# Hybrid transformer trunk: attention, pooling, convolution, cross-attention and MLP layers

A Trainium2 kernel in Tile, and a series of changes to it. Each change is traced through the code, then its result is given.

The kernel keeps activations transposed as [128, 1024] tiles and splits most fp32 operands of its products into a high and a low part, so such a product takes three matmuls on the PE into PSUM. Python loops unroll everything: differential attention units interleaved with a `fill` generator of projections, then cross-attention, MLP and convolution layers with residuals kept in DRAM. Activation and Vector evacuate PSUM and make the splits, GpSimd does the `pow` of each norm and some memsets, and the DMA queues move weights and residual tiles. Most SBUF tiles share tag `A` with 44 slots, while PSUM has tags `g`, `b` and `f` with two slots each. Tracked reads and writes of tiles generate all semaphores, and a tile's slot returns when its last reader is done.

## The inputs

The reference program's inputs, by name, type and shape:

~~~text
x: float32 [1, 1024, 1024]
mem: float32 [1, 256, 1024]
rel_bias: float32 [32, 4]
mem_norm_g: float32 [1024]
norm_mix_g: float32 [2, 1024]
norm_xattn_g: float32 [2, 1024]
norm_mlp_g: float32 [2, 1024]
final_norm_g: float32 [1024]
ab_w_in: float32 [1, 1024, 2048]
ab_w_out: float32 [1, 1024, 1024]
lambda_q1: float32 [1, 64]
lambda_k1: float32 [1, 64]
lambda_q2: float32 [1, 64]
lambda_k2: float32 [1, 64]
subln_g: float32 [1, 128]
pool_w: float32 [1, 4, 128, 128]
pool_scale: float32 [1, 512]
conv_w_in: float32 [1, 1024, 3072]
conv_w: float32 [1, 3, 1024]
conv_w_out: float32 [1, 1024, 1024]
xattn_wq: float32 [2, 1024, 1024]
xattn_wkv: float32 [2, 1024, 2048]
xattn_wo: float32 [2, 1024, 1024]
mlp_w1: float32 [2, 1024, 4096]
mlp_w2: float32 [2, 4096, 1024]
~~~

## The kernel

This version passes the check below. Parts that the changes do not touch are left out, as marked.

~~~python
import math
from contextlib import ExitStack
import numpy as np
import concourse.bass as bass
import concourse.tile as tile
from concourse import mybir
from concourse._compat import with_exitstack
from concourse.masks import make_identity
F32 = mybir.dt.float32
F32R = mybir.dt.float32r
AF = mybir.ActivationFunctionType
ALU = mybir.AluOpType
AX = mybir.AxisListType
P = 128
D = 1024
S = 1024
KT = D // P
M = 256
H = 512
EPS = 1e-6
NEG = -1.0e30
LAMBDA_INIT = 0.8 - 0.6 * math.exp(0.0)
NSLOT = 44
WR = 4
RATE = 1.9
YGAP = 6
GROUPS = (3, 2, 1, 0)
IN_ORDER = {mybir.EngineType.PE, mybir.EngineType.Activation, mybir.EngineType.DVE}
G_MIX, G_X, G_MLP, G_FIN, G_MEM = (0, 8), (16, 24), (32, 40), 48, 56
C_CONV, C_PSC, C_SUB = 64, 88, 92
NVEC = 93
@with_exitstack
def hybrid_trunk(ctx: ExitStack, tc: tile.TileContext, xT, memT, vecs, lams, rel, onehot, negrow, invcnt,
                 w_qk0, w_in, w_out, pool_w, conv_in, conv_out, wq, wkv, wo, w1, w2, out):
    nc = tc.nc
    cp = ctx.enter_context(tc.tile_pool(name="cp", bufs=1))
    sb = ctx.enter_context(tc.tile_pool(name="sb", bufs=1))
    small = ctx.enter_context(tc.tile_pool(name="small", bufs=8))
    pp = ctx.enter_context(tc.tile_pool(name="pp", bufs=2, space=bass.MemoryType.PSUM))
    dp = ctx.enter_context(tc.tile_pool(name="dp", bufs=1, space=bass.MemoryType.DRAM))
    def slot(name, dt=F32, shape=(P, S)):
        return sb.tile(list(shape), dt, tag="A", bufs=NSLOT, name=name)
    def pair(name, shape=(P, S)):
        return slot(f"{name}h", F32R, shape), slot(f"{name}l", F32R, shape)
    def psg(name, shape=(P, S)):
        return pp.tile(list(shape), F32, tag="g", bufs=2, name=name)
    def psb(name, shape=(P, H), tag="b"):
        return pp.tile(list(shape), F32, tag=tag, bufs=2, name=name)
    def f32(t):
        return t.bitcast(F32)
    def half(h):
        return slice(h * H, (h + 1) * H)
    def cut(hi, lo, src, scale=None):
        if scale is None:
            nc.scalar.activation(hi, src, AF.Copy)
            nc.vector.tensor_sub(lo, src, f32(hi))
        else:
            nc.scalar.activation(hi, src, AF.Copy, scale=scale)
            nc.vector.scalar_tensor_tensor(lo, src, scale, f32(hi), op0=ALU.mult, op1=ALU.subtract)
    FLAT = (P, KT, P)
# ... lines 61 to 80 left out
    def w_load():
        while state["loaded"] < len(order):
# ... lines 83 to 87 left out
            for i, src in enumerate(srcs):
                raw = sb.tile(list(shape), F32, tag="wr", bufs=WR, name=f"wr{u}_{i}")
# ... lines 90 to 93 left out
    def w_cut():
        u, g = state["unit"], state["group"]
        if u >= len(order):
            return
        shape = list(order[u][0])
        raw = raws[u]
        hi = sb.tile(shape, F32R, tag="wh", bufs=2, name=f"wh{u}_{g}")
        lo = sb.tile(shape, F32R, tag="wl", bufs=2, name=f"wl{u}_{g}")
        done = False
        if len(raw) == 1:
            cut(hi, lo, raw[0])
            done = True
        else:
            a, b = raw[0], raw[1]
            if g == 0 and u in tails:
                t = sb.tile(shape, F32, tag="wt", bufs=1, name=f"wt{u}")
                raw.append(t)
                nc.vector.tensor_add(t[:, 4:], b[:, :4], b[:, 4:])
                nc.vector.tensor_sub(t[:, :4], b[:, :4], a[:, :4])
                nc.vector.tensor_sub(b[:, :4], a[:, :4], t[:, 4:])
                cut(hi, lo, a)
                nc.vector.tensor_add(a[:, 4:], a[:, 4:], b[:, :4])
            elif u in tails:
                if g < 3:
                    cut(hi, lo, raw[g])
                else:
                    cut(hi[:, :4], lo[:, :4], a[:, 4:])
                    done = True
            elif g == 0:
                t = sb.tile(shape, F32, tag="wt", bufs=1, name=f"wt{u}")
                raw.append(t)
                nc.vector.tensor_add(t[:, 4:], b[:, :4], b[:, 4:])
                nc.vector.tensor_sub(t[:, :4], a[:, :4], t[:, 4:])
                cut(hi, lo, a)
                nc.vector.tensor_sub(a[:, :4], b[:, :4], a[:, :4])
                nc.vector.tensor_add(a[:, 4:], a[:, 4:], t[:, :4])
            elif g == 1:
                cut(hi, lo, raw[2])
            elif g == 2:
                cut(hi, lo, a)
            else:
                cut(hi[:, :4], lo[:, :4], b[:, 4:])
                done = True
        cuts.append((hi, lo))
        state["group"] += 1
        if done:
            state["held"] -= min(len(raw), 2)
            state["unit"] += 1
            state["group"] = 0
            w_load()
# ... lines 144 to 149 left out
        def __init__(self):
            self.t = {}
        def part(self, k, i, h):
            return self.t[k][i][:, half(h)]
    class Halves(Act):
        def put(self, name, k, src):
            t = [slot(f"{name}{k}_{h}", F32R) for h in range(2)]
            self.t[k] = t
            for h in range(2):
                cut(t[h][:, :H], t[h][:, H:], src[:, half(h)])
        def part(self, k, i, h):
            return self.t[k][h][:, i * H : (i + 1) * H]
    def steps(outs, w, act, k, ks=KT):
        hi, lo = w
        for wt, i in ((hi, 0), (hi, 1), (lo, 0)):
            for h, ps in outs:
                nc.tensor.matmul(ps, wt[:, k, :], act.part(k, i, h),
                                 start=(k == 0 and wt is hi and i == 0), stop=(k == ks - 1 and wt is lo))
    def gemm(act, name, hooks=None):
        w = w_next()
        ps = psg(name)
        for k in range(KT):
            if hooks and k in hooks:
                hooks[k]()
            steps([(h, ps[:, half(h)]) for h in range(2)], w, act, k)
        return ps
    def gemm_halves(act, name, evac):
        w = w_next()
        for h in range(2):
            ps = psb(f"{name}_{h}", tag="f")
            for k in range(KT):
                steps([(h, ps)], w, act, k)
                yield
            evac(ps, h)
    SPLIT = ((0, 0, 0, True), (0, 1, 1, True), (1, 0, 0, False), (1, 1, 2, True), (2, 0, 0, False), (2, 1, 2, False),
             (3, 0, 0, False))
    ADDS = ([(0, 0)], [(0, 0)], [(0, 1)], [(1, 1)], [(1, 1)], [(0, 1)], [(1, 0)])
    TAIL = ((0, 0, 0, True), (0, 1, 1, True), (1, 0, 0, False), (3, 0, 1, True), (2, 0, 0, False), (1, 1, 2, True),
            (2, 1, 0, True))
    TAIL_ADDS = ([(0, 0)], [(0, 0)], [(0, 1)], [(1, 0)], [(1, 0), (1, 1)], [(1, 1), (0, 1)], [(0, 1)])
    class Split:
        def __init__(self, name):
            self.name, self.g = name, {}
        def group(self, g, j, raw):
            nm = f"{self.name}_{g}_{j}"
            if g < 3:
                self.g[g, j] = pair(nm)
                cut(*self.g[g, j], raw)
            else:
                t = slot(nm, F32R)
                self.g[g, j] = t[:, :H], t[:, H:]
                cut(*self.g[g, j], raw)
        def part(self, g, s, j, i):
            return self.g[g, j][i][:, s * H : (s + 1) * H]
    def combine(r0, r1, t, t4):
        nc.vector.tensor_sub(t[:, H:], r1[:, :H], r0[:, :H])
        nc.vector.tensor_sub(t[:, :H], t[:, H:], r1[:, H:])
        nc.vector.tensor_sub(r1[:, :H], r1[:, :H], r1[:, H:])
        nc.vector.tensor_add(t4, r0[:, H:], t[:, :H])
    def split_gemm(act, name, evac, hooks=None, first=False, tail=False):
        x, yz = psb(f"{name}_x", tag="f"), psg(f"{name}_yz")
        banks = x, yz[:, :H], yz[:, H:]
        ws, seen = [], set()
        nk = KT // 2
        def steps_of(i, ks):
            g, s, b, new = (TAIL if tail else SPLIT)[i]
            w = ws[i // 2]
            for j in ks:
                for n, (a, c) in enumerate(((0, 0), (0, 1), (1, 0))):
                    nc.tensor.matmul(banks[b], w[a][:, 4 * (i % 2) + j, :], act.part(g, s, j, c),
                                     start=(new and j == 0 and n == 0), stop=(j == nk - 1 and n == 2),
                                     skip_group_check=True)
        def out(i):
            with tc.high_priority():
                for n, h in (TAIL_ADDS if tail else ADDS)[i]:
                    evac(n, h, banks[(TAIL if tail else SPLIT)[i][2]], (n, h) not in seen)
                    seen.add((n, h))
        for i in range(7):
            if i % 2 == 0:
                ws.append(w_next())
            for fn in (hooks or {}).get(i, ()):
                fn()
            if first and i < 4:
                if i % 2 == 1:
                    early, late = ((0, 1), (0, 1)) if i == 1 else ((3, 2), (2, 3))
                    for q in early:
                        steps_of(q, range(nk - 1))
                    for q in late:
                        steps_of(q, range(nk - 1, nk))
                        out(q)
            else:
                steps_of(i, range(nk))
                out(i)
    def merged(*hooks):
        return {i: [f for h in hooks for f in h.get(i, ())] for i in range(7)}
    class Norm:
        def __init__(self, name, d=D):
            self.name, self.d, self.acc, self.rps = name, d, {}, {}
            self.ms = small.tile([P, KT], F32, tag="ms", name=f"{name}_ms")
            self.rcol = small.tile([P, KT], F32, tag="rcol", name=f"{name}_rcol")
            self.rbc = None
        def add(self, src, h=None):
            cs = slice(0, S) if h is None else half(h)
            if None not in self.acc:
                self.acc[None] = slot(f"{self.name}_acc")
                nc.scalar.activation(self.acc[None], src, AF.Square)
            else:
                acc, sq = self.acc[None], slot(f"{self.name}_sq")
                nc.scalar.activation(sq[:, cs], src, AF.Square)
                nc.vector.tensor_add(acc[:, cs], acc[:, cs], sq[:, cs])
        def stage1(self, halves=(0, 1)):
            for h in halves:
                acc = self.acc[None]
                ps = psb(f"{self.name}_n{h}", (P, 4, P))
                for i in range(4):
                    c = (4 * h + i) * P
                    nc.tensor.transpose(ps[:, i, :], acc[:, c : c + P], ident)
                nc.vector.tensor_reduce(self.ms[:, 4 * h : 4 * h + 4], ps, axis=AX.X, op=ALU.add)
            cs = slice(4 * halves[0], 4 * halves[-1] + 4)
            nc.vector.tensor_scalar(self.ms[:, cs], self.ms[:, cs], 1.0 / self.d, EPS, op0=ALU.mult, op1=ALU.add)
            nc.gpsimd.tensor_tensor(self.rcol[:, cs], self.ms[:, cs], mhalf[:, cs], op=ALU.pow)
        def stage2(self, halves=(0, 1)):
            if self.rbc is None:
                self.rbc = slot(f"{self.name}_rbc")
            for h in halves:
                ps = psb(f"{self.name}_b{h}", (P, 4, P))
                for i in range(4):
                    j = 4 * h + i
                    nc.tensor.transpose(ps[:, i, :], self.rcol[:, j : j + 1].to_broadcast([P, P]), ident)
                self.rps[h] = ps.rearrange("p a b -> p (a b)")
                nc.scalar.activation(self.rbc[:, half(h)], self.rps[h], AF.Copy)
    ident = cp.tile([P, P], F32, name="ident")
    make_identity(nc, ident)
    mhalf = cp.tile([P, KT], F32, name="mhalf")
    nc.gpsimd.memset(mhalf, -0.5)
    vec = cp.tile([P, NVEC], F32, name="vec")
    warm = cp.tile([P, KT], F32, name="warm")
    nc.scalar.activation(warm, mhalf, AF.Exp)
    def col(c):
        return vec[:, c : c + 1]
    toep = cp.tile([P, 4, 256], F32, name="toep")
    def bias_tile(h):
        bps = psb(f"bps{h}")
        brow = slot(f"brow{h}")
        nc.tensor.matmul(bps[:, :384], relt[:, h : h + 1].to_broadcast([P, P]), oneh[:, :384],
                         start=True, stop=True)
        nc.vector.tensor_add(brow[:, :384], bps[:, :384], oneh[:, 512:896])
        scr = dp.tile([P, 383], F32, name=f"scr{h}")
# ... lines 298 to 301 left out
    X = Act()
# ... lines 303 to 307 left out
    relt = cp.tile([P, 4], F32, name="relt")
    oneh = slot("oneh")
    lt = cp.tile([P, 4, 64], F32, name="lt")
    icnt = cp.tile([P, 4, 16], F32, name="icnt")
# ... lines 312 to 344 left out
    lp = cp.tile([P, 2, 64], F32, name="lp")
    nc.vector.tensor_mul(lp, lt[:, 0:4:2, :], lt[:, 1:4:2, :])
    ls = cp.tile([P, 2], F32, name="ls")
    nc.vector.tensor_reduce(ls, lp, axis=AX.X, op=ALU.add)
    nc.scalar.activation(ls, ls, AF.Exp)
    nlam = cp.tile([P, 1], F32, name="nlam")
    nc.vector.tensor_sub(nlam, ls[:, 1:2], ls[:, 0:1])
    nc.vector.tensor_scalar_add(nlam, nlam, -LAMBDA_INIT)
    sub_g = cp.tile([P, 1], F32, name="sub_g")
    nc.vector.tensor_scalar_mul(sub_g, col(C_SUB), 1.0 - LAMBDA_INIT)
    def scaled_half(ps, h, scale):
        t = slot("e")[:, :H]
        if scale:
# ... lines 358 to 361 left out
    def cut_half(t2, h, t):
        cut(t2[0][:, half(h)], t2[1][:, half(h)], t)
    def q_evac(t2, scale):
        return lambda ps, h: cut_half(t2, h, scaled_half(ps, h, scale))
    def v_evac(t2):
# ... lines 367 to 373 left out
    def heads(h):
        return pair(f"q{h}"), pair(f"k{h}"), pair(f"v{h}", (P, KT, P))
    def evacs(qkv):
        return q_evac(qkv[0], 0.125), q_evac(qkv[1], None), v_evac(qkv[2])
    qkv = {0: heads(0)}
    def fill_v0():
# ... lines 380 to 393 left out
        for e in ready:
            v_evac(qkv[0][2])(*e)
    def fill_qkv(h):
        qkv[h] = heads(h)
        for i, ev in enumerate(evacs(qkv[h])):
            yield from gemm_halves(X, f"qkv{h}_{i}", ev)
# ... lines 400 to 403 left out
    y_t, wait = {}, []
    def soon(n, fn):
        wait.append([n, fn])
    def tock():
        for e in list(wait):
# ... lines 409 to 412 left out
    def fill_u(g):
        w = 2 << g
        nm = f"u{g}"
        u = slot(f"{nm}_u")
        def ev(ps, h):
            nc.vector.tensor_mul(u[:, half(h)], ps, n0.rbc[:, half(h)])
        yield from gemm_halves(X, nm, ev)
        cur = {0: u}
        pc = {}
        def level(lvl):
            sh = 1 << lvl
            nxt = slot(f"{nm}_s{lvl}")
            nc.vector.tensor_add(nxt[:, sh:], cur[lvl][:, sh:], cur[lvl][:, : S - sh])
            nc.scalar.activation(nxt[:, :sh], cur[lvl][:, :sh], AF.Copy)
            cur[lvl + 1] = nxt
        def window():
            c, pl = cur[g + 1], slot(f"{nm}_p")
            nc.vector.tensor_mul(c[:, : w - 1], c[:, : w - 1], icnt[:, g, : w - 1])
            nc.vector.scalar_tensor_tensor(pl, c, 1.0 / w, u, op0=ALU.mult, op1=ALU.subtract)
            pc[0], pc[1] = pair(f"{nm}_p")
            cut(pc[0], pc[1], pl)
            soon(8, tail)
        def tail():
            y = slot(f"y{g}")
            y_t[g] = y
            for h in range(2):
                ps2 = psb(f"{nm}_ps2_{h}")
                for n, (a, b) in enumerate(((0, 0), (0, 1), (1, 0))):
                    nc.tensor.matmul(ps2, pw[a][:, g, :], pc[b][:, half(h)], start=(n == 0), stop=(n == 2))
                nc.scalar.activation(y[:, half(h)], ps2, AF.Copy, scale=col(C_PSC + g))
        for lvl in range(g + 1):
            soon(4 + 6 * lvl, lambda lvl=lvl: level(lvl))
        soon(4 + 6 * (g + 1), window)
    o_t = {}
    def attention():
        units = [(h, qi) for h in range(4) for qi in range(KT)]
        st = {}
        def qk(u):
            h, qi = units[u]
            q, k, _ = qkv[h]
            L = (qi + 1) * P
            nm = f"s{h}_{qi}"
            st[u] = dict(negm=small.tile([P, 2], F32, tag="negm", name=f"{nm}_negm"),
                         den=small.tile([P, 2], F32, tag="den", name=f"{nm}_den"),
# ... lines 457 to 469 left out
        def soft(u, m):
            h, qi = units[u]
            L = (qi + 1) * P
# ... lines 473 to 479 left out
        def mix(u):
            h, qi = units[u]
            L = (qi + 1) * P
            s = st[u]
            pr = s["pr"]
            rden = small.tile([P, 2], F32, tag="rden", name=f"rden{u}")
# ... lines 486 to 491 left out
        def turn(u):
            h, qi = units[u]
            p, j = qi // 2, qi % 2
            cs = slice(j * P, (j + 1) * P)
            if j == 0:
                at[h, p] = [pair(f"at{h}_{p}_{g}", (P, 4, 256)) for g in range(p // 2 + 1)]
            a = at[h, p]
            for g in range(len(a)):
                n = min(4, qi + 1 - 4 * g)
                if n <= 0:
                    continue
                tp = psb(f"tp{u}_{g}", (P, 4, P))
                for i in range(n):
                    ki = 4 * g + i
                    nc.tensor.transpose(tp[:, i, :], st[u]["pr"][0][:, ki * P : (ki + 1) * P], ident)
                cut(a[g][0][:, :n, cs], a[g][1][:, :n, cs], tp[:, :n, :])
            if j == 0:
                kz = qi + 1
                for i in range(2):
                    nc.gpsimd.memset(f32(a[kz // 4][i][:, kz % 4, cs]), 0.0)
            del st[u]
        def pv(h, p):
            if p == 0:
                o_t[h] = slot(f"o{h}")
            a, v = at.pop((h, p)), qkv[h][2]
            po = psb(f"po{h}_{p}")
            last = 2 * p + 1
            for ki in range(last + 1):
                for n, (i, j) in enumerate(((0, 0), (0, 1), (1, 0))):
                    nc.tensor.matmul(po[:, :256], v[i][:, ki, :], a[ki // 4][j][:, ki % 4, :],
                                     start=(ki == 0 and n == 0), stop=(ki == last and n == 2))
            nc.scalar.activation(o_t[h][:, p * 256 : (p + 1) * 256], po[:, :256], AF.Copy)
        pend = []
        def later(n, fn):
            pend.append([n, fn])
        def tick():
            for e in list(pend):
# ... lines 529 to 535 left out
            def fin():
                sn.stage2()
                nc.vector.scalar_tensor_tensor(o_t[h], o_t[h], sub_g, sn.rbc, op0=ALU.mult, op1=ALU.mult)
            def mid():
                sn.stage1()
                later(2, fin)
            later(1, mid)
        def pv_last(h):
            pv(h, 3)
            sub_ln(h)
        def cost(u):
            return 1.0 + 5.0 * (units[u][1] + 1) / KT
# ... lines 548 to 573 left out
    def mem_load():
        mem["raw"] = [slot(f"mem{i}", F32, (P, 4, M)) for i in range(2)]
        for i in range(2):
            nc.sync.dma_start(mem["raw"][i], memT[i])
    def mem_parts():
        mh = mem["raw"]
        acc = slot("macc", F32, (P, 2, M))
        x = [pair(f"mem{i}", (P, 4, M)) for i in range(2)]
        mem["x"] = [x[0][0], x[1][0]], [x[0][1], x[1][1]]
        def squares(i):
            msq = slot(f"msq{i}", F32, (P, 4, M))
            nc.scalar.activation(msq, mh[i], AF.Square)
            nc.vector.tensor_reduce(acc[:, i, :], msq.rearrange("p k m -> p m k"), axis=AX.X, op=ALU.add)
        def parts(k):
            i, kk = k // 4, k % 4
            cut(x[i][0][:, kk, :], x[i][1][:, kk, :], mh[i][:, kk, :], col(G_MEM + k))
        def rms():
            nc.vector.tensor_add(acc[:, 0, :], acc[:, 0, :], acc[:, 1, :])
            ps = psb("mnps", (P, 4, P))
            for i in range(2):
                nc.tensor.transpose(ps[:, i, :], acc[:, 0, i * P : (i + 1) * P], ident)
            ms = small.tile([P, KT], F32, tag="ms", name="mms")
            nc.vector.tensor_reduce(ms[:, :2], ps[:, :2, :], axis=AX.X, op=ALU.add)
            nc.vector.tensor_scalar(ms[:, :2], ms[:, :2], 1.0 / D, EPS, op0=ALU.mult, op1=ALU.add)
            mem["r"] = cp.tile([P, 2], F32, name="rm")
            nc.gpsimd.tensor_tensor(mem["r"], ms[:, :2], mhalf[:, :2], op=ALU.pow)
        for k in range(KT):
            soon(4 + k, lambda k=k: parts(k))
        for i in range(2):
            soon(13 + 2 * i, lambda i=i: squares(i))
        soon(18, rms)
    kvd = {}
    def fill_kv(l):
        pend = []
        for c in range(4):
            nm = f"kv{l}_{c}"
            ps = [psb(f"{nm}_ps{mt}", tag="f") for mt in range(2)]
            for kp in range(4):
                w = w_next()
                for kk in range(2):
                    k = 2 * kp + kk
                    for mt in range(2):
                        for n, (i, j) in enumerate(((0, 0), (0, 1), (1, 0))):
                            nc.tensor.matmul(ps[mt], mem["x"][i][k // 4][:, k % 4, mt * P : (mt + 1) * P],
                                             w[j][:, kk, :],
                                             start=(k == 0 and n == 0), stop=(k == KT - 1 and n == 2))
                        yield
                if kp == 0:
                    for fn in pend:
                        fn()
                    pend = []
            d = dp.tile([P, S], F32, name=f"{nm}_d")
            kvd[l, c] = d
            t = slot(f"{nm}_t", F32, (P, 2, H))
            for mt in range(2):
                nc.scalar.activation(t[:, mt, :], ps[mt], AF.Copy, scale=mem["r"][:, mt : mt + 1])
            if c < 2:
                def fin(nm=nm, t=t, d=d):
                    t2 = slot(f"{nm}_t2", F32, (P, 4, M))
                    for jj in range(2):
                        tp = psb(f"{nm}_tp{jj}", (P, 2, M))
                        for j in range(2):
                            for mt in range(2):
                                nc.tensor.transpose(tp[:, j, mt * P : (mt + 1) * P],
                                                    t[:, mt, (2 * jj + j) * P : (2 * jj + j + 1) * P], ident)
                        nc.scalar.activation(t2[:, 2 * jj : 2 * jj + 2, :], tp, AF.Copy)
                    nc.scalar.dma_start(d, t2.rearrange("p a b -> p (a b)"))
                pend.append(fin)
            else:
                nc.scalar.dma_start(d, t.rearrange("p a b -> p (a b)"))
    def chain():
        for h in range(1, 4):
            yield from fill_u(GROUPS[h - 1])
            if h == 3:
                mem_load()
            yield from fill_qkv(h)
        mem_parts()
        yield from fill_u(GROUPS[3])
        yield from fill_kv(0)
    fill = chain()
    done = 0
    def run_fill(n):
        nonlocal done
        for _ in range(n):
            if next(fill, "end") == "end":
                return False
            tock()
            done += 1
# ... lines 662 to 675 left out
    Y = Halves()
# ... lines 677 to 681 left out
    def h_load(n, name):
        t = slot(f"{name}h{n}")
        nc.sync.dma_start(t, hd[n])
        return t
    def h_store(n, t, name):
        hd[n] = dp.tile([P, S], F32, name=f"{name}hd{n}")
        nc.scalar.dma_start(hd[n], t)
    def operand(nx, n, t, g_col, name):
        nx.t[n] = pair(f"{name}_x{n}")
        cut(*nx.t[n], t, col(g_col + n))
    def residual(act, g_col, name, split=False):
        nx, nn = (Split(f"{name}_x") if split else Act()), Norm(name)
        ahead = [h_load(0, name), h_load(1, name)]
        r = [None, None]
        for n in range(KT):
            t = ahead.pop(0)
            if n + 2 < KT:
                ahead.append(h_load(n + 2, name))
            if split and n % 2 == 0:
                r = [slot(f"{name}_r{n}_{h}") for h in range(2)]
            j = n // 2
            def scaled(h):
                nc.scalar.activation(r[h][:, half(n % 2)], t[:, half(h)], AF.Copy, scale=col(g_col + n))
            if split and n == KT - 1:
                w, ps = w_next(), psg(f"{name}_{n}")
                for h in range(2):
                    for k in range(KT):
                        steps([(h, ps[:, half(h)])], w, act, k)
                    nc.vector.tensor_add(t[:, half(h)], t[:, half(h)], ps[:, half(h)])
                    scaled(h)
                    if h == 0:
                        nx.group(0, j, r[0])
                        nn.add(t[:, half(h)], h)
                    else:
                        w_cut()
            else:
                ps = gemm(act, f"{name}_{n}")
                nc.vector.tensor_add(t, t, ps)
                if split:
                    for h in range(2):
                        scaled(h)
                    if n % 2 == 1:
                        nx.group(0, j, r[0])
                else:
                    operand(nx, n, t, g_col, name)
                nn.add(t)
            if split and n % 2 == 1:
                tt, t4 = (slot(f"{name}_t{i}_{j}") for i in range(2))
                combine(r[0], r[1], tt, t4[:, :H])
                nx.group(1, j, tt)
                if n < KT - 1:
                    nx.group(2, j, r[1])
                    nx.group(3, j, t4[:, :H])
            if split and n == KT - 1:
                nx.late = {2: [lambda: nx.group(2, j, r[1])], 3: [lambda: nn.add(t[:, half(1)], 1)],
                           4: [lambda: nx.group(3, j, t4[:, :H]), lambda: h_store(n, t, name)]}
            else:
                h_store(n, t, name)
        return nx, nn
    X, nrm = residual(Y, G_X[0], "X1", split=True)
    def cross(l, X, nrm, g_next, name):
        kvp = {}
        def kv_get(c):
            for cc, sh in ((c, (P, 4, M)), (2 + c, (P, 2, H))):
                t = slot(f"{name}kv{cc}", F32, sh)
                nc.sync.dma_start(t.rearrange("p a b -> p (a b)"), kvd[l, cc])
                kvp[cc] = pair(f"{name}kv{cc}", sh)
                nc.scalar.activation(kvp[cc][0], t, AF.Copy)
                nc.vector.tensor_sub(kvp[cc][1], t, f32(kvp[cc][0]))
        rc = small.tile([P, KT], F32, tag="rc16", name=f"{name}_rc16")
        Q = Act()
        def query(p, hooks):
            r = [slot(f"{name}q{p}_r{n}") for n in range(2)]
            for n in range(2):
                Q.t[2 * p + n] = pair(f"{name}q{2 * p + n}")
            def evac(n, h, ps, new):
                q, d = [x[:, half(h)] for x in Q.t[2 * p + n]], r[n][:, half(h)]
                if (n, h) == (1, 0):
                    cut(*q, ps)
                elif new:
                    nc.scalar.activation(d, ps, AF.Copy)
                else:
                    nc.vector.tensor_add(d, d, ps)
                    if (n, h) == (1, 1):
                        cut(*q, d)
                    elif h == 1:
                        cut(*Q.t[2 * p], r[0])
            split_gemm(X, f"{name}q{p}", evac, hooks, first=(p == 0))
        def divide():
            nc.vector.tensor_scalar_mul(rc, nrm.rcol, 1.0 / 16.0)
        units = [(h, th) for h in range(4) for th in range(2)]
        st, O = {}, {}
        class OA:
            def part(self, k, i, h):
                return O[k // 2, h][i][:, k % 2, :]
        def score(u):
            h, th = units[u]
            nm = f"{name}s{u}"
            Kp = kvp[h // 2]
            ps = psg(nm, (P, 4, M))
            for i in range(4):
                ti = 4 * th + i
                for d in range(2):
                    for n, (a, b) in enumerate(((0, 0), (0, 1), (1, 0))):
                        nc.tensor.matmul(ps[:, i, :], Q.t[2 * h + d][a][:, ti * P : (ti + 1) * P],
                                         Kp[b][:, 2 * (h % 2) + d, :],
                                         start=(d == 0 and n == 0), stop=(d == 1 and n == 2))
            mx = small.tile([P, 4], F32, tag="mx", name=f"{nm}_mx")
            nc.vector.tensor_reduce(mx, ps, axis=AX.X, op=ALU.max, negate=True)
            nc.vector.tensor_mul(mx, mx, rc[:, 4 * th : 4 * th + 4])
            den = small.tile([P, 4], F32, tag="den4", name=f"{nm}_den")
            pr = slot(f"{nm}_p", F32, (P, 4, M))
            for i in range(4):
                nc.scalar.activation(pr[:, i, :], ps[:, i, :], AF.Exp, bias=mx[:, i : i + 1],
                                     scale=rc[:, 4 * th + i : 4 * th + i + 1], accum_out=den[:, i : i + 1])
            st[u] = pr, den
        def norm_p(u):
            pr, den = st[u]
            rd = small.tile([P, 4], F32, tag="rd4", name=f"{name}rd{u}")
            nc.vector.reciprocal(rd, den)
            for i in range(4):
                nc.vector.tensor_scalar_mul(pr[:, i, :], pr[:, i, :], rd[:, i : i + 1])
        def turn(u):
            pr, _ = st[u]
            pt = pair(f"{name}pt{u}", (P, 2, H))
            for mb in range(2):
                tp = psb(f"{name}tp{u}_{mb}")
                for i in range(4):
                    nc.tensor.transpose(tp[:, i * P : (i + 1) * P], pr[:, i, mb * P : (mb + 1) * P], ident)
                cut(pt[0][:, mb, :], pt[1][:, mb, :], tp)
            st[u] = pt
        def pv(u):
            h, th = units[u]
            pt, Vp = st.pop(u), kvp[2 + h // 2]
            O[h, th] = pair(f"{name}o{u}", (P, 2, H))
            for d in range(2):
                po = psb(f"{name}po{u}_{d}", tag="f")
                c0 = (h % 2) * 256 + d * P
                for mb in range(2):
                    for n, (i, j) in enumerate(((0, 0), (0, 1), (1, 0))):
                        nc.tensor.matmul(po, Vp[i][:, mb, c0 : c0 + P], pt[j][:, mb, :],
                                         start=(mb == 0 and n == 0), stop=(mb == 1 and n == 2))
                cut(O[h, th][0][:, d, :], O[h, th][1][:, d, :], po)
        n = len(units)
        for p, hooks in enumerate((merged(X.late, {5: [nrm.stage1]}), {1: [divide]}, {},
                                   {2: [lambda: kv_get(0)], 4: [lambda: kv_get(1)], 6: [lambda: score(0)]})):
            query(p, hooks)
        norm_p(0)
        for u in range(n + 1):
            if u + 1 < n:
                score(u + 1)
            if u >= 1:
                pv(u - 1)
            if u < n:
                turn(u)
            if u + 1 < n:
                norm_p(u + 1)
        return residual(OA(), g_next, f"{name}o", split=True)
    def with_norm(nrm):
        return [{5: nrm.stage1}, {1: nrm.stage2}]
    def mlp(l, X, nrm, g_next, name):
        gd = {}
        b0 = lambda: nrm.rbc[:, :H].unsqueeze(1).to_broadcast([P, 2, H])
        b1 = lambda: nrm.rbc[:, H:].unsqueeze(1).to_broadcast([P, 2, H])
        def squares(t, b):
            v = t.rearrange("p (a b) -> p a b", a=2)
            nc.vector.scalar_tensor_tensor(v, v, 0.0, b(), op0=ALU.max, op1=ALU.mult)
            nc.scalar.activation(t, t, AF.Square)
        def up(p, hooks):
            nm = f"{name}a{p}"
            r = [slot(f"{nm}_r{h}") for h in range(2)]
            def evac(n, h, ps, new):
                d = r[h][:, n * H : (n + 1) * H]
                if new and (n, h) != (1, 0):
                    nc.scalar.activation(d, ps, AF.Copy)
                elif new:
                    nc.vector.tensor_copy(d, ps)
                else:
                    nc.vector.tensor_add(d, d, ps)
            split_gemm(X, nm, evac, hooks, first=(p == 0))
            x = []
            def sums():
                x.extend(slot(f"{nm}_t{i}") for i in range(2))
                combine(r[0], r[1], x[0], x[1][:, :H])
            def store():
                gd[p] = [dp.tile([P, S if g < 3 else H], F32, name=f"{nm}_d{g}") for g in range(4)]
# ... lines 868 to 870 left out
        A = [Split(f"{name}A{c}") for c in range(4)]
# ... lines 872 to 880 left out
            def run():
                for j in js:
                    A[c].group(g, j, raw.pop((c, g, j)))
# ... lines 884 to 902 left out
        for c in range(4):
            for p in range(KT // 2):
                t, ahead = ahead, []
                tail = fin and c == 3 and p == KT // 2 - 1
                def look():
                    q = (c, p + 1) if p < KT // 2 - 1 else (c + 1, 0)
                    if q[0] < 4:
                        ahead.extend(h_load(2 * q[1] + i, f"{name}b{q[0]}") for i in range(2))
                def squares_of(n, h):
                    return lambda: nn.add(t[n][:, half(h)], h)
                def evac(n, h, ps, new):
                    d = t[n][:, half(h)]
                    nc.vector.tensor_add(d, d, ps)
                todo = [rest, {1: [look]}]
                if p == 0:
                    todo.append(prepare(c, 0))
                elif c < 3:
                    todo.append(prepare(c + 1, KT // 2 - p))
                if c == 0 and p < 2:
                    todo.append(late[p])
                if tail:
                    todo.append({3: [squares_of(0, 0)], 5: [squares_of(1, 0)], 6: [squares_of(1, 1), lambda: nn.stage1((0,))]})
                split_gemm(A[c], f"{name}b{c}_{p}", evac, merged(*todo), tail=tail)
                def keep(t=t, p=p, c=c):
                    for i in range(2):
                        h_store(2 * p + i, t[i], f"{name}b{c}")
                def done(i, t=t, p=p):
                    def run():
                        n = 2 * p + i
                        if fin:
                            hd[n] = t[i]
                        else:
                            operand(nx, n, t[i], g_next, f"{name}b")
                        nn.add(t[i])
                    return run
                if c < 3:
                    rest = {2: [keep]}
                elif tail:
                    hd.update({2 * p + i: t[i] for i in range(2)})
                    squares_of(0, 1)()
                    rest = {}
                else:
                    rest = {1: [done(0)], 2: [done(1)], 4: [] if fin else [keep]}
        for fns in merged(rest).values():
            for fn in fns:
                fn()
        return nx, nn
    def conv_mixer(X, nrm, g_next, name):
        hooks = with_norm(nrm)
        Y = Halves()
        for j in range(KT):
            nm = f"{name}{j}"
            psc = gemm(X, f"{nm}c", hooks.pop(0) if hooks else None)
            cg, z = slot(f"{nm}_cg"), slot(f"{nm}_z")
            if nrm.rbc is not None:
                nc.vector.tensor_mul(cg, psc, nrm.rbc)
            psx = gemm(X, f"{nm}x", hooks.pop(0) if hooks else None)
            if j == 0:
                nc.vector.tensor_mul(cg, psc, nrm.rbc)
            nc.vector.tensor_mul(z, psx, nrm.rbc)
            nc.vector.tensor_mul(z, z, cg)
            y = slot(f"{nm}_y")
            nc.scalar.activation(y, z, AF.Copy, scale=col(C_CONV + 16 + j))
            nc.vector.scalar_tensor_tensor(y[:, 1:], z[:, : S - 1], col(C_CONV + 8 + j), y[:, 1:],
                                           op0=ALU.mult, op1=ALU.add)
            nc.vector.scalar_tensor_tensor(y[:, 2:], z[:, : S - 2], col(C_CONV + j), y[:, 2:],
                                           op0=ALU.mult, op1=ALU.add)
            nc.vector.tensor_mul(y, y, nrm.rbc)
            psb_ = gemm(X, f"{nm}b")
            nc.vector.tensor_mul(y, y, psb_)
            Y.put(f"{nm}g", j, y)
        return residual(Y, g_next, f"{name}o", split=True)
    X, nrm = cross(0, X, nrm, G_MLP[0], "c0")
    X, nrm = mlp(0, X, nrm, G_MIX[1], "m0")
    X, nrm = conv_mixer(X, nrm, G_X[1], "cv")
    X, nrm = cross(1, X, nrm, G_MLP[1], "c1")
    _, fn = mlp(1, X, nrm, None, "m1")
    SHARED = (4, 5)
    def scaled_out(k, h):
        f = hd[k][:, half(h)]
        if k in SHARED:
            nc.gpsimd.tensor_mul(f, f, fn.rbc[:, half(h)])
        else:
            nc.vector.scalar_tensor_tensor(f, f, col(G_FIN + k), fn.rps[h], op0=ALU.mult, op1=ALU.mult)
        (nc.sync if k % 2 else nc.scalar).dma_start(out[k][:, half(h)], f)
    for k in SHARED:
        nc.scalar.activation(hd[k], hd[k], AF.Copy, scale=col(G_FIN + k))
    fn.stage2((0,))
    for k in (4, 0, 1, 2):
        scaled_out(k, 0)
    fn.stage1((1,))
    for k in (3, 6, 7, 5):
        scaled_out(k, 0)
    fn.stage2((1,))
    for k in (4, 0, 1, 2, 5, 3, 6, 7):
        scaled_out(k, 1)
def _layout(inp):
    a = {n: np.asarray(v) for n, v in inp.items()}
    def tiles(w):
        k, n = w.shape[-2:]
        v = w.reshape(w.shape[:-2] + (k // P, P, n // P, P))
        return np.moveaxis(v, (-2, -3, -4), (-4, -3, -2))
    def cols(v):
        return v.reshape(-1, P).T
    g = {}
    g["xT"] = a["x"][0].T.reshape(KT, P, S)
    g["memT"] = a["mem"][0].T.reshape(2, 4, P, M).transpose(0, 2, 1, 3)
    g["vecs"] = np.concatenate(
        [cols(a["norm_mix_g"]), cols(a["norm_xattn_g"]), cols(a["norm_mlp_g"]), cols(a["final_norm_g"]),
         cols(a["mem_norm_g"]), cols(a["conv_w"]), cols(a["pool_scale"]), cols(a["subln_g"])], axis=1)
    g["lams"] = np.stack([a["lambda_q1"][0], a["lambda_k1"][0], a["lambda_q2"][0], a["lambda_k2"][0]])[None]
    g["rel"] = np.concatenate([a["rel_bias"], np.zeros((P - 32, 4), np.float32)])
    n = np.arange(256)
    big = 16 + (np.log(np.maximum(n, 1).astype(np.float32) / 16) / math.log(8.0) * 16).astype(np.int32)
    bucket = np.where(n < 16, n, np.minimum(big, 31))
    oh = np.zeros((P, 384), np.float32)
    j = np.arange(256)
    oh[bucket[255 - j], j] += 1.0
    oh[31, j] -= 1.0
    g["onehot"] = oh
    ng = np.zeros((1, 384), np.float32)
    ng[0, 256:] = NEG
    g["negrow"] = ng
    ic = np.zeros((1, 4, 16), np.float32)
    for i in range(4):
        w = 2 << i
        ic[0, i, : w - 1] = w / np.arange(1, w, dtype=np.float32)
    g["invcnt"] = ic
    g["w_qk0"] = np.concatenate([a["ab_w_in"][0][:, i * H : i * H + P] for i in range(2)], axis=1).reshape(KT, P, 256)
    g["w_in"] = tiles(a["ab_w_in"][0])
    g["w_out"] = tiles(a["ab_w_out"][0])
    g["pool_w"] = a["pool_w"][0].transpose(1, 0, 2)
    g["conv_in"] = tiles(a["conv_w_in"][0])
    g["conv_out"] = tiles(a["conv_w_out"][0])
    g["wkv"] = a["xattn_wkv"].reshape(2, 4, 2, P, 4, H).transpose(0, 4, 1, 3, 2, 5)
    g["wo"] = tiles(a["xattn_wo"])
    halves = [0, 2, 4, 6, 1, 3, 5, 7]
    g["wq"] = tiles(a["xattn_wq"])[..., halves, :]
    g["w1"] = tiles(a["mlp_w1"])[..., halves, :]
    g["w2"] = tiles(a["mlp_w2"].reshape(2, 4, D, D))[..., halves, :]
    names = ("xT memT vecs lams rel onehot negrow invcnt w_qk0 w_in w_out pool_w conv_in conv_out "
             "wq wkv wo w1 w2").split()
    return {n: np.ascontiguousarray(g[n]) for n in names}
def kernel(**inputs):
# ... lines 1047 to 1050 left out
    for name, a in _layout(inputs).items():
        arrays[f"in_{name}_dram"] = a
        args.append(nc.dram_tensor(f"in_{name}_dram", a.shape, mybir.dt.from_np(a.dtype), kind="ExternalInput").ap())
    args.append(nc.dram_tensor("out_0_dram", (KT, P, S), F32, kind="ExternalOutput").ap())
# ... lines 1055 to 1060 left out
~~~

## The check

Each version is built for the chip and then run in the instruction-level simulator with its race detector on. The run must end, and the outputs must be finite and agree with the reference within bounds. A version can fail by a data race (a PSUM bank conflict among them), a semaphore race, a deadlock, NaN or inf, wrong values, a read of memory that it has not written, or a refusal by the build. The simulator fills memory that was never written with NaN and refuses most reads of bytes that still belong to an earlier tile. Tile gives a tile its slot at its first write; tiles of one tag take their slots in the order in which the code first writes them, while other ready work may be reordered; a deadlock over slots is found when the kernel is built.

## Change 1, to the kernel above

~~~diff
--- before.py
+++ after.py
@@ -248,7 +248,7 @@
             self.ms = small.tile([P, KT], F32, tag="ms", name=f"{name}_ms")
             self.rcol = small.tile([P, KT], F32, tag="rcol", name=f"{name}_rcol")
             self.rbc = None
-        def add(self, src, h=None):
+        def add(self, src, h=None, last=False):
             cs = slice(0, S) if h is None else half(h)
             if None not in self.acc:
                 self.acc[None] = slot(f"{self.name}_acc")
@@ -256,7 +256,7 @@
             else:
                 acc, sq = self.acc[None], slot(f"{self.name}_sq")
                 nc.scalar.activation(sq[:, cs], src, AF.Square)
-                nc.vector.tensor_add(acc[:, cs], acc[:, cs], sq[:, cs])
+                (nc.vector if last else nc.gpsimd).tensor_add(acc[:, cs], acc[:, cs], sq[:, cs])
         def stage1(self, halves=(0, 1)):
             for h in halves:
                 acc = self.acc[None]
~~~

`Norm.add` gains a `last` flag, and its addition of `sq` into `acc` is issued on GpSimd unless that flag is set, which no caller yet does. Two things are to be checked: whether every GpSimd addition into `acc` is complete before `stage1` transposes it, and whether the `_sq` tiles of tag `A` are released so that later first writes get slots without a circular wait.

`Norm.add` squares `src` into a fresh `_sq` tile on the Activation engine, and the next line updates `acc[:, cs]` in place. Both operands are fp32 tiles in SBUF, which GpSimd can reach. `stage1` reads `acc` through `nc.tensor.transpose`, a tracked read after write, so the PE waits on the addition's semaphore. The Trainium skill's page GPSIMD Engine Reference states that an instruction completes only when all eight cores are done and their writes have landed in SBUF. In `cross` the last half is added at hook 3 of `X.late`, and `stage1` stands at hook 5. The transposes therefore see every addition.

A split `residual` writes `acc` at n = 0 and then eight `_sq` tiles: six for n = 1 to 6 and two halves for n = 7. The one reader of each is the addition on the following line, which first-writes nothing. The printed GpSimd `pow` and zero memset take no new tag `A` slot either. A later first write that takes the slot of a `_sq` tile thus waits on an earlier addition that itself needs no slot, so the change closes no circle.

Verdict: it passes the check.

Result: the version passed the check.

## Change 2, to the kernel above

~~~diff
--- before.py
+++ after.py
@@ -505,10 +505,6 @@
                     ki = 4 * g + i
                     nc.tensor.transpose(tp[:, i, :], st[u]["pr"][0][:, ki * P : (ki + 1) * P], ident)
                 cut(a[g][0][:, :n, cs], a[g][1][:, :n, cs], tp[:, :n, :])
-            if j == 0:
-                kz = qi + 1
-                for i in range(2):
-                    nc.gpsimd.memset(f32(a[kz // 4][i][:, kz % 4, cs]), 0.0)
             del st[u]
         def pv(h, p):
             if p == 0:
@@ -741,28 +737,39 @@
     X, nrm = residual(Y, G_X[0], "X1", split=True)
     def cross(l, X, nrm, g_next, name):
         kvp = {}
-        def kv_get(c):
-            for cc, sh in ((c, (P, 4, M)), (2 + c, (P, 2, H))):
-                t = slot(f"{name}kv{cc}", F32, sh)
-                nc.sync.dma_start(t.rearrange("p a b -> p (a b)"), kvd[l, cc])
-                kvp[cc] = pair(f"{name}kv{cc}", sh)
-                nc.scalar.activation(kvp[cc][0], t, AF.Copy)
-                nc.vector.tensor_sub(kvp[cc][1], t, f32(kvp[cc][0]))
+        def kv_load(cc):
+            sh = (P, 4, M) if cc < 2 else (P, 2, H)
+            t = slot(f"{name}kv{cc}", F32, sh)
+            nc.sync.dma_start(t.rearrange("p a b -> p (a b)"), kvd[l, cc])
+            kvp[cc] = t
+        def kv_cut(cc):
+            t = kvp[cc]
+            kvp[cc] = pair(f"{name}kv{cc}", (P, 4, M) if cc < 2 else (P, 2, H))
+            cut(*kvp[cc], t)
         rc = small.tile([P, KT], F32, tag="rc16", name=f"{name}_rc16")
-        Q = Act()
+        Q, kept = Act(), {}
+        def q_cut(n):
+            Q.t[n] = pair(f"{name}q{n}")
+            cut(*Q.t[n], kept[n])
         def query(p, hooks):
             r = [slot(f"{name}q{p}_r{n}") for n in range(2)]
-            for n in range(2):
+            last = p == KT // 2 - 1
+            if last:
+                kept.update({2 * p + n: r[n] for n in range(2)})
+            for n in range(0 if last else 2):
                 Q.t[2 * p + n] = pair(f"{name}q{2 * p + n}")
             def evac(n, h, ps, new):
-                q, d = [x[:, half(h)] for x in Q.t[2 * p + n]], r[n][:, half(h)]
-                if (n, h) == (1, 0):
+                d = r[n][:, half(h)]
+                q = None if last else [x[:, half(h)] for x in Q.t[2 * p + n]]
+                if (n, h) == (1, 0) and not last:
                     cut(*q, ps)
                 elif new:
                     nc.scalar.activation(d, ps, AF.Copy)
                 else:
                     nc.vector.tensor_add(d, d, ps)
-                    if (n, h) == (1, 1):
+                    if last:
+                        pass
+                    elif (n, h) == (1, 1):
                         cut(*q, d)
                     elif h == 1:
                         cut(*Q.t[2 * p], r[0])
@@ -824,9 +831,12 @@
                 cut(O[h, th][0][:, d, :], O[h, th][1][:, d, :], po)
         n = len(units)
         for p, hooks in enumerate((merged(X.late, {5: [nrm.stage1]}), {1: [divide]}, {},
-                                   {2: [lambda: kv_get(0)], 4: [lambda: kv_get(1)], 6: [lambda: score(0)]})):
+                                   {1: [lambda: kv_load(0)], 2: [lambda: kv_cut(0)],
+                                    4: [lambda: kv_load(2), lambda: score(0)],
+                                    6: [lambda: kv_cut(2), lambda: kv_load(1), lambda: kv_load(3)]})):
             query(p, hooks)
         norm_p(0)
+        soon = {0: [lambda: kv_cut(1)], 1: [lambda: q_cut(6)], 2: [lambda: kv_cut(3)], 3: [lambda: q_cut(7)]}
         for u in range(n + 1):
             if u + 1 < n:
                 score(u + 1)
@@ -836,6 +846,8 @@
                 turn(u)
             if u + 1 < n:
                 norm_p(u + 1)
+            for fn in soon.get(u, ()):
+                fn()
         return residual(OA(), g_next, f"{name}o", split=True)
     def with_norm(nrm):
         return [{5: nrm.stage1}, {1: nrm.stage2}]
~~~

The zero memset in `turn` is removed, and `cross` loads and cuts its key/value tiles and last two query tiles in separate steps. Two things are to be checked: whether every block of the `at` pairs that `pv` reads across 256 columns has been written, and whether each `kv_cut` and `q_cut` precedes the first `score` or `pv` that reads its pair.

In `turn`, query tile `qi` writes `a[g][0][:, :n, cs]` and its low twin, with `n = min(4, qi + 1 - 4 * g)`. For h = 0 and p = 0 the pair `at0_0_0` has two writers. `qi` = 0 has n = 1 and writes block 0 in columns 0 to 127. `qi` = 1 has n = 2 and writes blocks 0 and 1 in columns 128 to 255. Block 1, columns 0 to 127, now has no writer. `pv(0, 0)` has `last` = 1, and at `ki` = 1 its first matmul streams `a[0][0][:, 1, :]` over all 256 columns. Half of them are bytes that an earlier tile of tag `A` left in the slot. On a chip those stale values, times `v`, would also enter the output of query tile 0.

The second place lies later and is in order. `kv_cut(0)` at hook 2 precedes `score(0)` at hook 4, and `kv_cut(2)` at hook 6 precedes `pv(0)`. `kv_cut(1)` at u = 0 precedes `score(4)`, `kv_cut(3)` at u = 2 precedes `pv(4)`, and both `q_cut` calls, at u = 1 and 3, precede `score(6)`. The earlier read in `pv(0, 0)` decides.

Verdict: it reads memory that it has not written, or goes out of bounds.

Result: the version read memory that it had not written, or went out of bounds.

~~~text
RuntimeError: Attempt to read data for sbuf tensor at0_0_0h_536 (id: 102) accessed memory that's potentially conflicting with
  - n0_sq_297 (line 42, id: 62)
~~~

## Change 3, to the kernel above

~~~diff
--- before.py
+++ after.py
@@ -206,7 +206,7 @@
         nc.vector.tensor_sub(t[:, :H], t[:, H:], r1[:, H:])
         nc.vector.tensor_sub(r1[:, :H], r1[:, :H], r1[:, H:])
         nc.vector.tensor_add(t4, r0[:, H:], t[:, :H])
-    def split_gemm(act, name, evac, hooks=None, first=False, tail=False):
+    def split_gemm(act, name, evac, hooks=None, first=False, tail=False, middle=None):
         x, yz = psb(f"{name}_x", tag="f"), psg(f"{name}_yz")
         banks = x, yz[:, :H], yz[:, H:]
         ws, seen = [], set()
@@ -215,6 +215,8 @@
             g, s, b, new = (TAIL if tail else SPLIT)[i]
             w = ws[i // 2]
             for j in ks:
+                if tail and (i, j) == (6, nk // 2):
+                    middle()
                 for n, (a, c) in enumerate(((0, 0), (0, 1), (1, 0))):
                     nc.tensor.matmul(banks[b], w[a][:, 4 * (i % 2) + j, :], act.part(g, s, j, c),
                                      start=(new and j == 0 and n == 0), stop=(j == nk - 1 and n == 2),
@@ -268,18 +270,31 @@
             cs = slice(4 * halves[0], 4 * halves[-1] + 4)
             nc.vector.tensor_scalar(self.ms[:, cs], self.ms[:, cs], 1.0 / self.d, EPS, op0=ALU.mult, op1=ALU.add)
             nc.gpsimd.tensor_tensor(self.rcol[:, cs], self.ms[:, cs], mhalf[:, cs], op=ALU.pow)
-        def stage2(self, halves=(0, 1)):
+        def stage1_last(self, h, last):
+            cs = slice(4 * h, 4 * h + 4)
+            ps = psb(f"{self.name}_n{h}", (P, KT))
+            for n, t in enumerate((self.acc[None], last)):
+                for j in range(cs.start, cs.stop):
+                    nc.tensor.matmul(ps[:, j : j + 1], t[:, j * P : (j + 1) * P], ones, start=(n == 0),
+                                     stop=(n == 1), skip_group_check=True)
+            nc.vector.tensor_scalar(self.ms[:, cs], ps[:, cs], 1.0 / self.d, EPS, op0=ALU.mult, op1=ALU.add)
+            nc.gpsimd.tensor_tensor(self.rcol[:, cs], self.ms[:, cs], mhalf[:, cs], op=ALU.pow)
+        def stage2(self, halves=(0, 1), twice=False):
             if self.rbc is None:
                 self.rbc = slot(f"{self.name}_rbc")
             for h in halves:
-                ps = psb(f"{self.name}_b{h}", (P, 4, P))
-                for i in range(4):
-                    j = 4 * h + i
-                    nc.tensor.transpose(ps[:, i, :], self.rcol[:, j : j + 1].to_broadcast([P, P]), ident)
-                self.rps[h] = ps.rearrange("p a b -> p (a b)")
-                nc.scalar.activation(self.rbc[:, half(h)], self.rps[h], AF.Copy)
+                for tag in ("b", "f") if twice else ("b",):
+                    ps = psb(f"{self.name}_{tag}{h}", (P, 4, P), tag=tag)
+                    for i in range(4):
+                        j = 4 * h + i
+                        nc.tensor.transpose(ps[:, i, :], self.rcol[:, j : j + 1].to_broadcast([P, P]), ident)
+                    bank = ps.rearrange("p a b -> p (a b)")
+                    self.rps.setdefault(h, bank)
+                nc.scalar.activation(self.rbc[:, half(h)], bank, AF.Copy)
     ident = cp.tile([P, P], F32, name="ident")
     make_identity(nc, ident)
+    ones = cp.tile([P, 1], F32, name="ones")
+    nc.gpsimd.memset(ones, 1.0)
     mhalf = cp.tile([P, KT], F32, name="mhalf")
     nc.gpsimd.memset(mhalf, -0.5)
     vec = cp.tile([P, NVEC], F32, name="vec")
@@ -921,8 +936,15 @@
                 if c == 0 and p < 2:
                     todo.append(late[p])
                 if tail:
-                    todo.append({3: [squares_of(0, 0)], 5: [squares_of(1, 0)], 6: [squares_of(1, 1), lambda: nn.stage1((0,))]})
-                split_gemm(A[c], f"{name}b{c}_{p}", evac, merged(*todo), tail=tail)
+                    hd.update({2 * p + i: t[i] for i in range(2)})
+                    def ends(n, h):
+                        with tc.high_priority():
+                            sq = slot(f"{nn.name}_sq")
+                            nc.scalar.activation(sq[:, half(h)], t[n][:, half(h)], AF.Square)
+                            nn.stage1_last(h, sq)
+                    todo.append({3: [squares_of(0, 0)], 6: [lambda: ends(1, 0), squares_of(1, 1)]})
+                split_gemm(A[c], f"{name}b{c}_{p}", evac, merged(*todo), tail=tail,
+                           middle=lambda: nn.stage2((0,), True))
                 def keep(t=t, p=p, c=c):
                     for i in range(2):
                         h_store(2 * p + i, t[i], f"{name}b{c}")
@@ -938,8 +960,9 @@
                 if c < 3:
                     rest = {2: [keep]}
                 elif tail:
-                    hd.update({2 * p + i: t[i] for i in range(2)})
-                    squares_of(0, 1)()
+                    ends(0, 1)
+                    with tc.high_priority():
+                        nn.stage2((1,), True)
                     rest = {}
                 else:
                     rest = {1: [done(0)], 2: [done(1)], 4: [] if fin else [keep]}
@@ -977,24 +1000,20 @@
     X, nrm = conv_mixer(X, nrm, G_X[1], "cv")
     X, nrm = cross(1, X, nrm, G_MLP[1], "c1")
     _, fn = mlp(1, X, nrm, None, "m1")
-    SHARED = (4, 5)
+    SHARED = (4, 5), (0, 1)
     def scaled_out(k, h):
         f = hd[k][:, half(h)]
-        if k in SHARED:
+        if k in SHARED[h]:
             nc.gpsimd.tensor_mul(f, f, fn.rbc[:, half(h)])
         else:
             nc.vector.scalar_tensor_tensor(f, f, col(G_FIN + k), fn.rps[h], op0=ALU.mult, op1=ALU.mult)
-        (nc.sync if k % 2 else nc.scalar).dma_start(out[k][:, half(h)], f)
-    for k in SHARED:
-        nc.scalar.activation(hd[k], hd[k], AF.Copy, scale=col(G_FIN + k))
-    fn.stage2((0,))
-    for k in (4, 0, 1, 2):
+        (nc.scalar if h and k % 2 == 0 else nc.sync).dma_start(out[k][:, half(h)], f)
+    for h in range(2):
+        for k in SHARED[h]:
+            nc.scalar.activation(hd[k][:, half(h)], hd[k][:, half(h)], AF.Copy, scale=col(G_FIN + k))
+    for k in (4, 0, 1, 2, 5, 3, 7, 6):
         scaled_out(k, 0)
-    fn.stage1((1,))
-    for k in (3, 6, 7, 5):
-        scaled_out(k, 0)
-    fn.stage2((1,))
-    for k in (4, 0, 1, 2, 5, 3, 6, 7):
+    for k in (0, 3, 4, 5, 1, 6, 2, 7):
         scaled_out(k, 1)
 def _layout(inp):
     a = {n: np.asarray(v) for n, v in inp.items()}
~~~

The final norm's row sums become matmuls against `ones` in `stage1_last`, `stage2` runs inside and directly after the last `split_gemm`, and the output scaling is redistributed. Two things are to be checked: whether each column of `ps` keeps its `acc` product as written when the `sq` matmul adds to it, and whether the bank in `rps[0]` stays intact until `scaled_out` has read it.

`stage1_last` takes `ps` as [128, 8] fp32, eight columns of one bank. For n = 0 it issues four matmuls with `start=(n == 0)` true, one per column, and for n = 1 four without. The Trainium skill's page PSUM — Partial Sum Buffer states that a start matmul clears the written bits of its whole 2 KiB bank on the quadrants it writes, and that a matmul without start overwrites where the bit is clear. Each output spans 128 partitions, hence all four quadrants. For h = 0 the start at j = 1 clears column 0, j = 2 clears column 1, and j = 3 clears column 2. At n = 1 the `sq` product overwrites columns 0, 1 and 2; only column 3 adds. For h = 1, columns 4, 5 and 6 go the same way.

`rps[0]` keeps its tag `b` bank through `setdefault`. The next `stage1_last` takes the first one's slot, and `stage2((1,), True)` takes that slot in turn, so `rps[0]` stays intact for `scaled_out`.

In six of eight blocks `ms` counts 128 of the 1024 squares, so `rcol` is too large and positions 0 to 383 and 512 to 895 are overscaled.

Verdict: it gives wrong values.

Result: the version gave wrong values.

~~~text
output 0 (1, 1024, 1024): relative error 1.591e+00 (under 2e-2 is asked for); farthest at (0, 303, 52): 119.06372833251953 for 36.14396286010742
~~~

## Change 4, to the kernel above

~~~diff
--- before.py
+++ after.py
@@ -517,9 +517,11 @@
             po = psb(f"po{h}_{p}")
             last = 2 * p + 1
             for ki in range(last + 1):
+                c0 = P if ki == last else 0
                 for n, (i, j) in enumerate(((0, 0), (0, 1), (1, 0))):
-                    nc.tensor.matmul(po[:, :256], v[i][:, ki, :], a[ki // 4][j][:, ki % 4, :],
-                                     start=(ki == 0 and n == 0), stop=(ki == last and n == 2))
+                    nc.tensor.matmul(po[:, c0:256], v[i][:, ki, :], a[ki // 4][j][:, ki % 4, c0:],
+                                     start=(ki == 0 and n == 0), stop=(ki == last and n == 2),
+                                     skip_group_check=True)
             nc.scalar.activation(o_t[h][:, p * 256 : (p + 1) * 256], po[:, :256], AF.Copy)
         pend = []
         def later(n, fn):
~~~

In the attention `pv`, the matmuls for the last key block cover only columns 128 to 255 of `po`, with the group check skipped. Two things are to be checked: whether columns 0 to 127 of `po` hold their complete sum without that key block, and whether the narrower matmuls add to columns that the `ki == 0` start has marked as written.

Columns 0 to 127 of `po` belong to query tile 2p, and `last` is 2p + 1. In `turn`, `qi` = 2p has j = 0 and `kz = qi + 1`, which equals `last`; `nc.gpsimd.memset` puts 0.0 into that block's columns 0 to 127 in both tiles of the pair. The products no longer issued were `v` times zero. The sum in these columns is complete after `ki` = 2p. The slice `c0:` reads columns 128 to 255 of block 2p + 1, which `turn` of `qi` = 2p + 1 writes, since its blocks run up to `qi`.

Start is true only for `ki` = 0 and n = 0. `last` is at least 1, so that matmul has `c0` = 0, covers 256 columns and sets their bits. `po` owns a bank of tag `b`, so no other start clears it meanwhile. The Trainium skill's PSUM page states that a matmul without start adds where the bit is set, and that the closing flag has no observable effect. The narrow matmuls therefore add to columns 128 to 255, and the activation reads 256 complete columns.

Verdict: it passes the check.

Result: the version passed the check.
